# Multi-layer recurrent, attention and feed-forward network over 256 tokens

A Trainium2 kernel in Tile, and a series of changes to it. Each change is traced through the code, then its result is given.

`body` records every operation in a `Recorder`, and `emit` then issues them under a manual schedule, with tiles handed out by tag. Weight blocks arrive in `raw` tiles, and `split` turns each half chunk into a float32r high part by the scalar engine and a low remainder by the vector engine. Each product with these split weights is three matmuls into a PSUM bank: high by high and the two cross terms. Results are evicted, added into `x`, normalised, transposed by the tensor engine and written as high and low halves by `spread` for the next phase. Deferred turns queued with `later` are issued by `run_due` once `self.pe` reaches their time, or by `flush` just before a matmul reads their target.

## The inputs

The reference program's inputs, by name, type and shape:

~~~text
x: float32 [1, 256, 1024]
c: float32 [1, 1024]
mod_w: float32 [2, 1024, 6144]
mod_b: float32 [2, 6144]
norm_mix: float32 [2, 1024]
norm_ffn: float32 [2, 1024]
lru_w_in: float32 [1, 1024, 2560]
lru_conv_w: float32 [1, 4, 1280]
lru_conv_b: float32 [1, 1280]
lru_w_gates: float32 [1, 5, 256, 512]
lru_b_gates: float32 [1, 2, 1280]
lru_lambda: float32 [1, 1280]
lru_w_out: float32 [1, 1280, 1024]
kv_mod_w: float32 [1024, 2048]
kv_mod_b: float32 [2048]
kv_norm: float32 [1024]
w_kv: float32 [1024, 1024]
attn_w_q: float32 [1, 1024, 1024]
attn_w_o: float32 [1, 1024, 1024]
rel_bias: float32 [8, 32]
ffn_w_gate: float32 [2, 1024, 2816]
ffn_w_up: float32 [2, 1024, 2816]
ffn_w_down: float32 [2, 2816, 1024]
final_norm: float32 [1024]
p_2: float32 [2, 1, 256, 256]
positions_2: int32 [1, 256]
norm_gains_2: float32 [2, 8, 1024]
w_in_2: float32 [2, 1024, 1952]
q_norm_2: float32 [2, 256]
w_q_up_2: float32 [2, 256, 768]
kv_norm_2: float32 [2, 128]
w_kv_up_2: float32 [2, 128, 1024]
group_out_norm_2: float32 [2, 1024]
w_out_2: float32 [2, 1024, 1024]
ffn_gate_2: float32 [2, 2, 1024, 2816]
ffn_up_2: float32 [2, 2, 1024, 2816]
ffn_down_2: float32 [2, 2, 2816, 1024]
w_ple_2: float32 [2, 256, 1024]
w_ple_gate_2: float32 [2, 1024, 1024]
~~~

## The kernel

This version passes the check below. Parts that the changes do not touch are left out, as marked.

~~~python
import math
from bisect import insort
from contextlib import ExitStack
import numpy as np
import concourse.bass as bass
import concourse.bacc as bacc
import concourse.tile as tile
from concourse import mybir
from concourse.bass_utils import run_bass_kernel_spmd
FT = mybir.dt.float32
FR = mybir.dt.float32r
I32 = mybir.dt.int32
AF = mybir.ActivationFunctionType
OP = mybir.AluOpType
AX = mybir.AxisListType
P = 128
T = 256
D = 1024
KD = 8
LW = 1280
KL = 10
FF = 2816
KF = 22
CH = 16
EPS = 1e-6
MASKED = -1e30
GRP = 6
def rows(a, k, cols):
    return a[k * P:(k + 1) * P, cols]
def span(n):
    return slice(n * P, (n + 1) * P)
class Phase:
    def __init__(self, kind, order, src, nk):
        self.kind, self.order, self.src, self.nk = kind, order, src, nk
        self.base = None
def dense(nu, nk, src, first=GRP):
    first = min(first, nu)
    order = [(u, k) for k in range(nk) for u in range(first)]
    order += [(u, k) for u in range(first, nu) for k in range(nk)]
    return Phase("T", order, src, nk)
def inner(nu, nk, src):
    return dense(nu, nk, src, first=0)
def moving(nk, src, units=1, width=4):
    return Phase("V", [(n * width + u, k) for n in range(units) for k in range(nk) for u in range(width)], src, nk)
C1 = 256 + 128
C2 = C1 + 32
ROT = np.concatenate([np.arange(32), 16 + np.arange(16), np.arange(16)])
KR_COLS = C1 + np.concatenate([ROT, ROT])
def z_cols(u):
    if u in (4, 5):
        return span(u - 4)
    if u == 10:
        return slice(256, 384)
    if u == 11:
        return KR_COLS
    g, i = divmod(u, 6)
    return np.concatenate([C2 + (i // 2) * 512 + h * 64 + (i % 2) * 32 + np.arange(32) for h in range(4 * g, 4 * g + 4)])
def q_cols(h):
    return h * 96 + np.concatenate([np.arange(64), 64 + ROT])
def kn_cols(u):
    r = np.arange(64)
    return np.concatenate([(2 * u) * 128 + r, (2 * u + 1) * 128 + r])
def v_cols(u):
    r = np.arange(64)
    return np.concatenate([(2 * u) * 128 + 64 + r, (2 * u + 1) * 128 + 64 + r])
def gate_up(g, u, i):
    def src(a, n, k):
        j, c = divmod(n, 8)
        m = j * 4 + c % (4 if j < 5 else 2)
        return rows(a[u if c >= (4 if j < 5 else 2) else g][i], k, span(m))
    return moving(KD, src, 11)
def plan():
    ph = {}
    ph["lx"] = Phase("T", [(u, k) for k in range(4) for u in range(KL)]
                     + [(u, k) for v in range(0, KL, 2) for k in range(4, KD) for u in (v, v + 1)],
                     lambda a, u, k: rows(a["lru_w_in"][0], k, span(KL + u)), KD)
    ph["lg"] = Phase("T", [(h * 4 + u, k) for h in range(5) for u in range(4) for k in range(2)],
                     lambda a, n, k: rows(a["lru_w_gates"][0, n // 4], k, span(n % 4)), 2)
    ph["ly"] = inner(KL, KD, lambda a, u, k: rows(a["lru_w_in"][0], k, span(u)))
    ph["lo"] = moving(KL, lambda a, u, k: rows(a["lru_w_out"][0], k, span(u)), 1, 8)
    for l in range(2):
        if l == 1:
            ph["b1pl"] = moving(2, lambda a, u, k: rows(a["w_ple_2"][1], k, span(u)), 1, 8)
            ph["kv"] = moving(KD, lambda a, u, k: rows(a["w_kv"], k, span(4 + u)))
            ph["kk"] = dense(4, KD, lambda a, u, k: rows(a["w_kv"], k, span(u)))
            ph["aq"] = dense(KD, KD, lambda a, u, k: rows(a["attn_w_q"][0], k, span(u)))
            ph["ao"] = moving(KD, lambda a, u, k: rows(a["attn_w_o"][0], k, span(u)), 1, 8)
            ph["b0pl"] = moving(2, lambda a, u, k: rows(a["w_ple_2"][0], k, span(u)), 1, 8)
        ph[f"gu{l}"] = gate_up("ffn_w_gate", "ffn_w_up", l)
        ph[f"dn{l}"] = moving(KF, lambda a, u, k, l=l: rows(a["ffn_w_down"][l], k, span(u)), 1, 8)
    for l in range(2):
        ph[f"b{l}gu0"] = gate_up("ffn_gate_2", "ffn_up_2", (l, 0))
        ph[f"b{l}dn0"] = moving(KF, lambda a, u, k, l=l: rows(a["ffn_down_2"][l, 0], k, span(u)), 1, 8)
        ph[f"b{l}vd"] = moving(KD, lambda a, u, k, l=l: rows(a["w_in_2"][l], k, slice(C2 + 1024 + u * P, C2 + 1152 + u * P)))
        ph[f"b{l}za"] = dense(6, KD, lambda a, u, k, l=l: rows(a["w_in_2"][l], k, z_cols(u)))
        ph[f"b{l}zb"] = inner(6, KD, lambda a, u, k, l=l: rows(a["w_in_2"][l], k, z_cols(6 + u)))
        ph[f"b{l}kn"] = inner(4, 1, lambda a, u, k, l=l: rows(a["w_kv_up_2"][l], k, kn_cols(u)))
        ph[f"b{l}vm"] = moving(1, lambda a, u, k, l=l: rows(a["w_kv_up_2"][l], k, v_cols(u)))
        ph[f"b{l}q"] = inner(8, 2, lambda a, u, k, l=l: rows(a["w_q_up_2"][l], k, q_cols(u)))
        ph[f"b{l}o"] = moving(8, lambda a, u, k, l=l: rows(a["w_out_2"][l], (k + 4) % 8, span(u)), 1, 8)
        ph[f"b{l}gu1"] = gate_up("ffn_gate_2", "ffn_up_2", (l, 1))
        ph[f"b{l}dn1"] = moving(KF, lambda a, u, k, l=l: rows(a["ffn_down_2"][l, 1], k, span(u)), 1, 8)
        ph[f"b{l}pg"] = moving(8, lambda a, u, k, l=l: rows(a["w_ple_gate_2"][l], k, span(u)), 2)
    n = 0
    for p in ph.values():
        if p.kind == "V":
            n = -(-n // 8) * 8
        p.base = n
        n += len(p.order)
    return ph, n
PLAN, NBLK = plan()
NCH = -(-NBLK // CH)
# ... lines 113 to 119 left out
MODS = [("m", 0, 1), ("m", 0, 0), ("m", 0, 2), ("m", 0, 4), ("m", 0, 3), ("m", 0, 5),
        ("kv", 0, 0), ("kv", 0, 1),
        ("m", 1, 1), ("m", 1, 0), ("m", 1, 2), ("m", 1, 4), ("m", 1, 3), ("m", 1, 5)]
NMOD = len(MODS)
MOD_PE = (0, 1, 2, 3, 4)
MOD_ROW = (2, 5, 10, 13)
JOBS = [(0, 0), (1, 0), (0, 1), (1, 1), (3, 0), (4, 0), (3, 1), (4, 1), (2, 0), (2, 1)]
JOBS += [(v, 0) for v in (6, 7, 8, 9, 5, 10, 11, 12, 13)]
JOB_AT = [0, 0, 0, 0, 0, 0, 0, 0, 5, 5, 22, 26, 29, 32, 36, 42, 47, 52, 66]
MOD_PART = {}
for _v, _i in JOBS:
    MOD_PART[_v, _i] = sum(2 if v in MOD_PE else 4 for v, i in MOD_PART)
def mod_stream(a):
    out = []
    for v, i in MOD_PART:
# ... lines 135 to 138 left out
        else:
            w = w.T.reshape(4, 2, P, D)
        out.append(w.transpose(0, 2, 1, 3).reshape(-1, P, 2 * D))
    return np.ascontiguousarray(np.concatenate(out))
def vec_list(a):
    return [("nm", a["norm_mix"]), ("nf", a["norm_ffn"]), ("kn", a["kv_norm"]), ("fn", a["final_norm"]),
            ("cw", a["lru_conv_w"]), ("cb", a["lru_conv_b"]), ("bg", a["lru_b_gates"]), ("lam", a["lru_lambda"]),
            ("c", a["c"]), ("mb", a["mod_b"]), ("kmb", a["kv_mod_b"]), ("ng", a["norm_gains_2"]),
            ("qn", a["q_norm_2"]), ("kvn", a["kv_norm_2"]), ("go", a["group_out_norm_2"])]
VEC_SIZES = [("nm", 16), ("nf", 16), ("kn", 8), ("fn", 8), ("cw", 40), ("cb", 10), ("bg", 20), ("lam", 10),
             ("c", 8), ("mb", 96), ("kmb", 16), ("ng", 128), ("qn", 4), ("kvn", 2), ("go", 16), ("cst", 16)]
VOFF = {}
# ... lines 151 to 154 left out
NVEC = _n
# ... lines 156 to 169 left out
def buckets():
    d = np.arange(T)
    df = np.maximum(d, 1).astype(np.float32)
    large = 16 + (np.log(df / np.float32(16)) / np.float32(math.log(8.0)) * np.float32(16)).astype(np.int32)
    return np.where(d < 16, d, np.minimum(large, 31))
# ... lines 175 to 194 left out
    def __init__(self, tag=None, epoch=None):
        self.tag, self.epoch = tag, epoch
        self.log = []
        self.real = None
        self.users = 0
        self.free_at = 0.0
class View:
    def __init__(self, mem, base, dims, off, part, dtype, chain):
        self.mem, self.base, self.dims, self.off = mem, base, dims, off
        self.part, self.dtype, self.chain = part, dtype, chain
    @property
    def shape(self):
        return [self.part[1] - self.part[0]] + [n for n, _ in self.dims]
# ... lines 208 to 227 left out
    def bitcast(self, dt):
        return View(self.mem, self.base, self.dims, self.off, self.part, dt, self.chain + [("bitcast", dt)])
    def split(self, n):
        (size, st), = self.dims
        return View(self.mem, self.base, [(size // n, st * n), (n, st)], self.off, self.part, self.dtype,
                    self.chain + [("split", n)])
    def split_last(self, n):
        d0, (size, st) = self.dims
        return View(self.mem, self.base, [d0, (size // n, st * n), (n, st)], self.off, self.part, self.dtype,
                    self.chain + [("split_last", n)])
    def flat(self):
        n = self.dims[0][0] * self.dims[1][0]
        return View(self.mem, self.base, [(n, 1)], self.off, self.part, self.dtype, self.chain + [("flat", None)])
    def to_broadcast(self, shape):
        v = View(self.mem, self.base, self.dims, self.off, self.part, self.dtype, self.chain + [("bc", shape)])
        v.dims = [(n, st if st and m == n else (st if m == n else 0)) for (m, st), n in zip(self.dims, shape[1:])]
        return v
    def region(self):
        return self.part[0], self.part[1], self.off, self.off + sum((n - 1) * st for n, st in self.dims) + 1
# ... lines 247 to 262 left out
def overlap(a, b):
    return a[0] < b[1] and b[0] < a[1] and a[2] < b[3] and b[2] < a[3]
class Op:
    pass
class Clock:
    WINDOW = 4096 / 1.2e3
    def __init__(self):
        self.n, self.busy, self.warm = 0, 0.0, False
# ... lines 271 to 282 left out
class Recorder:
    LEAD = 130.0
    def __init__(self, nc):
        self.nc = nc
        self.ops = []
        self.slots, self.reserve, self.count = {}, {}, {}
        self.epochs = []
        self.late_slots = []
        self.idle = None
        for e in ("tensor", "vector", "scalar", "gpsimd", "sync"):
            setattr(self, e, Engine(self, e))
    def fixed(self, real, shape, dtype):
        m = Mem()
        m.real = real
        return self.view(m, lambda mem: mem.real, shape, dtype)
    def view(self, mem, base, shape, dtype, off=0):
        dims, st = [], 1
        for n in reversed(shape[1:]):
            dims.insert(0, (n, st))
            st *= n
        return View(mem, base, dims, off, (0, shape[0]), dtype, [])
    def placed(self, shape, dtype):
        m = Mem(epoch=len(self.epochs) - 1)
        self.epochs[-1].append((m, shape, dtype))
        return self.view(m, lambda mem: mem.real, shape, dtype)
    def slot_tag(self, tag, tiles, reserve=0):
        self.slots[tag] = [(0.0, i, lambda t=t: t) for i, t in enumerate(tiles)]
        self.reserve[tag] = reserve
        self.count[tag] = [0, set(), 0]
    def slot(self, tag, shape, dtype, wrap=None):
        m = Mem(tag)
        m.seq = self.count[tag][0]
        self.count[tag][0] += 1
        return self.view(m, (lambda mem: wrap(mem.real())) if wrap else (lambda mem: mem.real()), shape, dtype)
# ... lines 317 to 506 left out
TABLES = {AF.Exp: {"exp"}, AF.Tanh: {"exp", "sigmoid"}, AF.Sigmoid: {"sigmoid"}, AF.Sqrt: {"sqrt"}, AF.Sin: {"sin"}}
TABLE_LOAD = 1.28
def cost_of(eng, method, out, ins, kw):
# ... lines 510 to 512 left out
    if eng == "tensor":
# ... lines 514 to 517 left out
        if lhs.dtype == FR:
            return n / 2.4e3 + 0.0133, 0.15
        if m <= 64 and n == 512:
            return 0.3, 0.2
        return 4 * max(n / 2.4e3, 0.0535), 0.15
    if eng == "scalar":
        ptrs = sum(isinstance(kw.get(x), View) for x in ("scale", "bias"))
        return 0.15 + 0.83e-3 * n + 0.025 * ptrs + 0.19 * isinstance(kw.get("accum_out"), View), 0.15
    if eng == "vector":
# ... lines 527 to 530 left out
        if method == "tensor_tensor_scan":
            return 0.155 + 2.1e-3 * n, 0.2
        fast = method in ("tensor_scalar", "tensor_copy", "memset") and not any(v.mem.tag == "bank" for v in ins)
        return 0.155 + 0.08 * isinstance(kw.get("accum_out"), View) + (0.56e-3 if fast else 1.02e-3) * n, 0.2
    return 0.8, 0.3
class Engine:
    def __init__(self, rec, name):
        self.rec, self.name = rec, name
    def __getattr__(self, method):
        rec, name = self.rec, self.name
        def call(*args, after=None, slow=0.0, share=1, lead=1e9, **kw):
            out = kw.get("out", args[0] if args else None)
            writes = [v for v in (out, kw.get("accum_out")) if isinstance(v, View)]
            reads = [v for i, v in enumerate(args) if i and isinstance(v, View)]
            reads += [v for k, v in kw.items() if k not in ("out", "accum_out") and isinstance(v, View)]
            if method == "dma_start":
                v = writes[0] if writes else reads[0]
# ... lines 548 to 555 left out
            def fn():
                real = lambda v: v.real() if isinstance(v, View) else v
                getattr(getattr(rec.nc, name), method)(*[real(v) for v in args], **{k: real(v) for k, v in kw.items()})
# ... lines 559 to 562 left out
        return call
class Tall:
    def __init__(self, t):
        self.t, self.mem = t, t.mem
    def held(self, k, t, part):
        return self.t[:, k, part * T + t * P:part * T + (t + 1) * P]
    def moved(self, k, part):
        return self.t[:, k, part * T:(part + 1) * T]
    def shape(self, ps):
        return ps
class Halved:
    def __init__(self, t):
        self.t, self.mem = t, t.mem
    def held(self, k, t, part):
        return self.t[:, t, part, k * P:(k + 1) * P]
    def moved(self, k, part):
        return self.t[:, :, part, k * P:(k + 1) * P]
    def shape(self, ps):
        return ps.split(P)
class Program:
    TAIL = 5
    def __init__(self, tc, ins, out):
        self.tc, self.nc0, self.ins, self.out = tc, tc.nc, ins, out
        self.nc = Recorder(tc.nc)
    def run(self, stop=None):
        with ExitStack() as ctx:
            self.memory(ctx)
            self.body()
            ctx.enter_context(self.tc.manual_schedule())
            self.pools = ctx.enter_context(ExitStack())
            self.opened = -1
            self.nc.emit(self.enter)
    def memory(self, ctx):
        tc, rec = self.tc, self.nc
        self.keep = ctx.enter_context(tc.tile_pool(name="keep", bufs=1))
        psum = ctx.enter_context(tc.tile_pool(name="psum", bufs=1, space=bass.MemoryType.PSUM))
        dram = ctx.enter_context(tc.tile_pool(name="dram", bufs=1, space=bass.MemoryType.DRAM))
        for tag, n, shape, dt, reserve in (("raw", 4, [P, CH * P], FT, None), ("whi", 5, [P, CH * P // 2], FR, None),
                                           ("wlo", 5, [P, CH * P // 2], FR, None), ("xhl", 1, [P, 2, 2, D], FR, None),
                                           ("sm", 32, [P, KL], FT, 2), ("n", 11, [P, 512], FT, 2),
                                           ("rb", 1, [P, T], FT, None), ("acc", 4, [P, T], FT, None),
                                           ("macc", 3, [P, D], FT, None)):
            rec.slot_tag(tag, [self.keep.tile(shape, dt, name=f"{tag}{i}") for i in range(n)], reserve)
        rec.slot_tag("bank", [psum.tile([P, 512], FT, name=f"bank{i}") for i in range(8)], 1)
        self.scr = dram.tile([8, 384], FT, name="scr")
        self.pls = dram.tile([4, P, D], FT, name="pls")
        self.modr = dram.tile([4, D], FT, name="modr")
    def enter(self, e):
# ... lines 611 to 617 left out
        pool = self.part.enter_context(tc.tile_pool(name=f"part{e}", bufs=1))
        for i, (m, shape, dt) in enumerate(self.nc.epochs[e]):
            m.real = pool.tile(shape, dt, name=f"part{e}_{i}")
    def const(self, shape, name, dt=FT):
        return self.nc.fixed(self.keep.tile(shape, dt, name=name), shape, dt)
    def epoch(self):
        self.nc.epochs.append([])
    def tl(self, shape, dt=FT):
        return self.nc.placed([P] + list(shape), dt)
    def bank(self):
        return self.nc.slot("bank", [P, 512], FT)
    def tmp(self):
        return self.wide(T)
    def wide(self, n=512):
        return self.nc.slot("n", [P, 512], FT)[:, :n]
    def row(self):
        return self.nc.slot("macc", [P, D], FT)
    def small(self, w):
        return self.nc.slot("sm", [P, KL], FT)[:, :w]
    def acc_tile(self):
        return self.nc.slot("acc", [P, T], FT)
    def xhl(self):
        return Halved(self.nc.slot("xhl", [P, 2, 2, D], FR))
    def vec(self, name, i, n=1):
        o = VOFF[name] + i
        return self.vecs[:, o:o + n]
    def xn(self, t, h):
        return self.x[:, t, h * 512:(h + 1) * 512]
    def later(self, d, fn, mem=None, t=None, ks=()):
        self.pending.append((self.pe + d, fn, mem, t, ks))
    def run_due(self):
        due = [p for p in self.pending if p[0] <= self.pe]
        self.pending = [p for p in self.pending if p[0] > self.pe]
        for p in due:
            p[1]()
    def flush(self, mem, k, t):
        hit = lambda p: p[2] is mem and (t is None or p[3] == t) and (k is None or k in p[4])
        due = [p for p in self.pending if hit(p)]
        self.pending = [p for p in self.pending if not hit(p)]
        for p in due:
            p[1]()
    def prefetch(self, c):
        while self.n_raw <= min(c, NCH - 1):
# ... lines 661 to 664 left out
            while True:
# ... lines 666 to 670 left out
                if JOBS[self.n_job - 1][0] not in MOD_PE:
                    break
    def split(self, c):
        nc = self.nc
        while self.n_split <= min(c, 2 * NCH - 1):
            i = self.n_split
            self.prefetch(i // 2)
            n = CH * P // 2
            r = self.raw[i // 2][:, (i % 2) * n:(i % 2 + 1) * n]
            h, l = nc.slot("whi", [P, n], FR), nc.slot("wlo", [P, n], FR)
            step = n // 2 if self.fine else n
            for a in range(0, n, step):
                b = slice(a, a + step)
                nc.scalar.activation(h[:, b], r[:, b], AF.Copy)
                nc.vector.tensor_sub(l[:, b], r[:, b], h[:, b].bitcast(FT))
            self.w[i] = (h, l)
            self.n_split += 1
    def block(self, i, n=1):
        c, b = divmod(i, CH // 2)
        self.prefetch(c // 2 + 1)
        self.split(c + 1)
        h, l = self.w[c]
        return h[:, b * P:(b + n) * P], l[:, b * P:(b + n) * P]
# ... lines 694 to 700 left out
    def start_job(self):
        v, i = JOBS[self.n_job]
        self.n_job += 1
        if v in MOD_PE:
            return self.mod_pe(v, i)
        return self.mod_col(v)
    def mod_raw(self, v, i, part, slow, r=None):
        if r is None:
            r = self.nc.slot("raw", [P, CH * P], FT)
        self.nc.sync.dma_start(r, self.ins["wm"][MOD_PART[v, i] + part], slow=slow)
        return r
# ... lines 712 to 724 left out
    def mod_products(self, ps, raw, part):
        for s in range(4):
            k = part * 4 + s
            self.nc.tensor.matmul(ps[32 * s:32 * s + 32], self.cs[:, k:k + 1].to_broadcast([P, 32]),
                                  raw[:, s * 512:(s + 1) * 512], start=(part == 0), stop=(part == 1))
# ... lines 730 to 738 left out
    def mod_sums(self, v, i, ps):
        nc = self.nc
        acc = self.wide()
        nc.scalar.activation(acc, ps, AF.Copy)
        pt = self.bank()
        for j in range(4):
            nc.tensor.transpose(pt[:, j * P:(j + 1) * P], acc[:, j * P:(j + 1) * P], self.ident)
        m = self.small(4)
        nc.vector.tensor_reduce(m, pt.split(P)[:, :, ::32], axis=AX.X, op=OP.add)
        self.mod_done(v, m, 4 * i, 4)
# ... lines 749 to 771 left out
    def fixed_row(self, i):
        g, r = self.row(), self.ins["rows"]
        self.nc.gpsimd.dma_start(g, bass.AP(tensor=r.tensor, offset=r.offset + i * D, ap=[[0, P], [1, D]]))
        return g
    def mm3(self, ps, w, x, k, start, stop, shared=False):
        (wh, wl), mm = w, self.nc.tensor.matmul
        ps = x.shape(ps)
        kw = {"skip_group_check": True} if shared else {}
        mm(ps, wh, x.moved(k, 0), start=start, stop=False, **kw)
        mm(ps, wh, x.moved(k, 1), start=False, stop=False, **kw)
        mm(ps, wl, x.moved(k, 0), start=False, stop=stop, **kw)
        self.pe += 0.36
        self.run_due()
    def units(self, name, x, evict, each=1):
        for _ in self.steps(name, x, evict, each=each):
            pass
    def steps(self, name, x, evict, at=lambda k, u: k, each=1):
        p = PLAN[name]
        seen, ps, done = {}, {}, []
        for j, (u, k) in enumerate(p.order):
# ... lines 792 to 799 left out
            self.flush(x.mem, at(k, u), None)
            self.mm3(ps[u][:, :T], w, x, at(k, u), seen[u] == 1 and first, seen[u] == p.nk, each > 1)
            if seen[u] < p.nk:
                continue
            done.append(u)
            if each == 1 or all(seen.get(v, 0) == p.nk for v in range(u - u % each, u - u % each + each)):
                for v in done:
# ... lines 807 to 810 left out
    def natural(self, name, x, evict, unit=0, halves=1, tail=0, at=lambda k: k):
        p = PLAN[name]
        nk = p.nk
        cut = 0 if tail is None else nk - tail
        order = [(k, t, h) for k in range(cut) for t in range(2) for h in range(halves)]
        order += [(k, t, h) for t in range(2) for h in range(halves) for k in range(cut, nk)]
        ps, w = {}, {}
        mm = self.nc.tensor.matmul
        for k, t, h in order:
            if (k, h) not in w:
                w[k, h] = self.block(p.base + ((unit * nk + k) * halves + h) * 4, 4)
            if (t, h) not in ps:
                ps[t, h] = self.bank()
            self.flush(x.mem, at(k), t)
            (wh, wl), o = w[k, h], ps[t, h]
            mm(o, x.held(at(k), t, 0), wh, start=(k == 0), stop=False)
            mm(o, x.held(at(k), t, 0), wl, start=False, stop=False)
            mm(o, x.held(at(k), t, 1), wh, start=False, stop=(k == nk - 1))
            self.pe += 0.68
            if k == nk - 1:
                evict(t, h, o)
            self.run_due()
    def turned(self, t, src, outs, k0=0, by_scalar=False):
        self.spread(t, self.transposed(src), outs, k0, by_scalar)
    def transposed(self, src):
        xt = self.bank()[:, :src.shape[1]]
        for j in range(src.shape[1] // P):
            self.nc.tensor.transpose(xt[:, j * P:(j + 1) * P], src[:, j * P:(j + 1) * P], self.ident)
        return xt
    def spread(self, t, xt, outs, k0, by_scalar=False):
        nc = self.nc
        n = xt.shape[1] // P
        for dst, g, sh in outs:
            u = xt[:, :n * P]
            hi, lo = (dst.t[:, t, i, k0 * P:(k0 + n) * P] for i in range(2))
            cols = [(slice(j * P, (j + 1) * P), slice(k0 + j, k0 + j + 1)) for j in range(n)]
            if g is not None and sh is None:
                for a, k in cols:
                    nc.scalar.activation(hi[:, a], u[:, a], AF.Copy, scale=g[:, k])
                    nc.vector.scalar_tensor_tensor(lo[:, a], u[:, a], g[:, k], hi[:, a].bitcast(FT), op0=OP.mult,
                                                   op1=OP.subtract)
                continue
            if sh is not None:
                v = self.wide(n * P)
                if by_scalar:
                    for a, k in cols:
                        nc.scalar.activation(v[:, a], u[:, a], AF.Identity, scale=g[:, k], bias=sh[:, k])
                else:
                    bc = lambda c: c[:, k0:k0 + n, None].to_broadcast([P, n, P])
                    nc.vector.tensor_mul(v.split(P), u.split(P), bc(g))
                    nc.vector.tensor_add(v.split(P), v.split(P), bc(sh))
                u = v
            nc.scalar.activation(hi, u, AF.Copy)
            nc.vector.tensor_sub(lo, u, hi.bitcast(FT))
    def turn_x(self, t, srcs, outs, d):
        def go():
            for h in range(2):
                self.turned(t, srcs[h], outs, 4 * h, outs[0][2] is not None)
        for dst, _, _ in outs[:1]:
            self.later(d, go, dst.mem, t, range(KD))
    def sumsq(self, acc, src, first=False):
        nc = self.nc
        if first:
            nc.scalar.activation(acc, src, AF.Square)
        else:
            s = self.tmp()
            nc.scalar.activation(s, src, AF.Square)
            nc.vector.tensor_add(acc, acc, s)
    def squares(self, n):
        acc = (self.acc_tile(), self.acc_tile()) if n > 1 else (self.acc_tile(),)
        def add(k, src):
            if k == n - 1:
                self.sumsq(acc[-1], src, True)
            else:
                self.sumsq(acc[0], src, k == 0)
        return acc, add
    def rnorm(self, accs, rb=None, copy=True):
        nc = self.nc
        n = len(accs)
# ... lines 890 to 892 left out
        for i, (acc, f) in enumerate(accs):
            for t in range(2):
                for j, part in enumerate(acc):
                    o = nc.tensor.matmul(ps[:, 2 * i + t:2 * i + t + 1], part[:, t * P:(t + 1) * P],
                                         self.ones[:, 0:1], start=(first is None), stop=(j == len(acc) - 1),
                                         skip_group_check=True, after=first)
                    first = first or o
        for i, (acc, f) in enumerate(accs):
# ... lines 901 to 905 left out
        for i in range(2 * n):
            nc.tensor.transpose(pb[:, i * P:(i + 1) * P], r[:, i:i + 1].to_broadcast([P, P]), self.ident)
        if not copy:
            return r, pb[:, :2 * n * P]
        nc.scalar.activation(rb, pb[:, :2 * n * P], AF.Copy)
        return r, rb
    def rstd(self, ss, f, eps=EPS):
        nc = self.nc
        c, m, r = self.small(1), self.small(1), self.small(1)
        if isinstance(eps, View):
            nc.vector.scalar_tensor_tensor(c, ss[:, 0:1], f, eps, op0=OP.mult, op1=OP.add)
        else:
            nc.vector.tensor_scalar(c, ss[:, 0:1], f, eps, op0=OP.mult, op1=OP.add)
        nc.vector.scalar_tensor_tensor(m, ss[:, 1:2], f, c, op0=OP.mult, op1=OP.add)
        nc.gpsimd.tensor_tensor(r, m, self.mhalf[:, :1], op=OP.pow)
        return r, m
    def square(self, src, ss, h):
        self.nc.scalar.activation(self.wide(src.shape[1]), src, AF.Square, accum_out=ss[:, h:h + 1])
    def hilo(self, dst, src):
        nc = self.nc
        nc.scalar.activation(dst[:, :T], src, AF.Copy)
        nc.vector.tensor_sub(dst[:, T:], src, dst[:, :T].bitcast(FT))
    def hilo_scaled(self, dst, src, g):
        nc = self.nc
        nc.scalar.activation(dst[:, :T], src, AF.Copy, scale=g)
        nc.vector.scalar_tensor_tensor(dst[:, T:], src, g, dst[:, :T].bitcast(FT), op0=OP.mult, op1=OP.subtract)
    def add_gated(self, g, then):
        nc = self.nc
        ss = {}
        def evict(t, h, ps):
            v = self.wide()
            nc.vector.tensor_mul(v, ps, g[:, h * 512:(h + 1) * 512])
            nc.vector.tensor_add(self.xn(t, h), self.xn(t, h), v)
            if h == 0:
                ss[t] = self.small(2)
            self.square(self.xn(t, h), ss[t], h)
            if h == 1:
                then(t, ss[t])
        return evict
    def add_normed(self, g, f, then, eps=None):
        nc = self.nc
        ss, held = {}, {}
        def evict(t, h, ps):
            if h == 0:
                ss[t], held[t] = self.small(2), []
            self.square(ps, ss[t], h)
            v = self.wide()
            nc.vector.tensor_mul(v, ps, g[:, h * 512:(h + 1) * 512])
            held[t].append(v)
            if h == 1:
                self.add_scaled(t, held[t], self.rstd(ss[t], f, eps[t] if eps else EPS)[0], then)
        return evict
    def add_scaled(self, t, v, r, then):
        s2 = self.small(2)
        for i in range(2):
            self.nc.vector.scalar_tensor_tensor(self.xn(t, i), v[i], r, self.xn(t, i), op0=OP.mult, op1=OP.add)
            self.square(self.xn(t, i), s2, i)
        then(t, s2)
    def modulate(self, outs, d=3.4):
        return lambda t, ss: self.turn_x(t, self.normed(t, ss), outs, d)
    def normed(self, t, ss):
        r = self.rstd(ss, 1.0 / D)[0]
        srcs = []
        for h in range(2):
            v = self.wide()
            self.nc.vector.tensor_scalar(v, self.xn(t, h), r, None, op0=OP.mult)
            srcs.append(v)
        return srcs
    def gained(self, outs, d=3.6):
        self.r, self.mean = {}, {}
        r, mean = self.r, self.mean
        def then(t, ss):
            r[t], mean[t] = self.rstd(ss, 1.0 / D)
            self.turn_x(t, [self.xn(t, 0), self.xn(t, 1)], outs, d)
        return then
    def body(self):
        nc, ins = self.nc, self.ins
        self.raw, self.w = {}, {}
        self.n_raw = self.n_split = self.n_job = 0
        self.job = None
        self.fine = False
        self.pe, self.pending = 0.0, []
        self.mod_rows, self.mod_dram = {}, {}
        self.embedded = {}
        self.vecs = self.const([P, NVEC], "vecs")
        nc.scalar.dma_start(self.vecs, ins["vec"])
        self.x = self.const([P, 2, D], "x")
        for t in range(2):
            nc.scalar.dma_start(self.x[:, t], ins["x"][t], slow=3.0)
        self.ident = self.const([P, P], "ident")
        nc.gpsimd.dma_start(self.ident, ins["ident"])
        self.ones = self.const([P, P], "ones")
        nc.vector.memset(self.ones, 1.0).first = True
        self.halves = self.const([P, P], "halves")
        nc.vector.memset(self.halves, 0.5)
        nc.idle = lambda bank: self.nc0.tensor.matmul(bank[:, :P], self.ones.real(), self.ones.real(), start=True,
                                                      stop=True)
        self.mhalf = self.const([P, 8], "mhalf")
        nc.vector.memset(self.mhalf, -0.5)
        self.mods = self.const([P, 8 * NMOD], "mods")
        self.cs = self.const([P, 8], "cs")
        self.silu(self.cs, self.vec("c", 0, 8), self.small(8))
# ... lines 1008 to 1010 left out
    def silu(self, out, c, th):
        nc = self.nc
        nc.scalar.activation(th, c, AF.Tanh, scale=0.5)
        nc.vector.scalar_tensor_tensor(out, th, 1.0, c, op0=OP.add, op1=OP.mult)
        nc.vector.tensor_scalar(out, out, 0.5, None, op0=OP.mult)
    def block1(self):
# ... lines 1017 to 1027 left out
        for t in range(2):
            ss = self.small(2)
            for i in range(2):
                self.square(self.xn(t, i), ss, i)
            r = self.rstd(ss, 1.0 / D)[0]
            for i in range(2):
                v = self.wide()
                nc.vector.tensor_scalar(v, self.xn(t, i), r, None, op0=OP.mult)
                xt[t, i] = self.transposed(v)
        g, sh = (self.mods[:, v * 8:(v + 1) * 8] for v in range(2))
        def ready(i):
            for t in range(2):
                self.spread(t, xt[t, i], [(h, g, sh)], 4 * i, by_scalar=t == 1)
        ready(0)
        self.n_job = 8
# ... lines 1043 to 1078 left out
    def lru(self, h):
# ... lines 1080 to 1083 left out
        def conv(u, ps):
            cw = lambda k: self.vec("cw", k * KL + u)
            o = xc[:, u]
            nc.scalar.activation(o, ps[:, :T], AF.Identity, scale=cw(3), bias=self.vec("cb", u))
            for k in (2, 1, 0):
                s = 3 - k
# ... lines 1090 to 1093 left out
        def gates(n, ps):
            hd, u = divmod(n, 4)
            i = hd * 2 + u % 2
            if u < 2:
                sig.append(nc.scalar.activation(q[:, i], ps[:, :T], AF.Sigmoid, bias=self.vec("bg", i)))
                nc.scalar.activation(tt[:, i], q[:, i], AF.Tanh, scale=sp4[:, i:i + 1])
            else:
                g = self.tmp()
                sig.append(nc.scalar.activation(g, ps[:, :T], AF.Sigmoid, bias=self.vec("bg", KL + i)))
                nc.vector.tensor_mul(ig[:, i], g, xc[:, i])
        for _ in self.steps("lg", Tall(xch), gates, lambda k, u: (u // 4) * 2 + k):
            pass
        for i in range(KL):
            nc.scalar.activation(q[:, i], q[:, i], AF.Exp, scale=nsp8[:, i:i + 1], after=sig[-1])
            s = self.tmp()
            nc.vector.scalar_tensor_tensor(s, q[:, i], 1.0, tt[:, i], op0=OP.add, op1=OP.mult)
            nc.vector.scalar_tensor_tensor(ig[:, i], q[:, i], 1.0, ig[:, i], op0=OP.add, op1=OP.mult)
            nc.scalar.activation(q[:, i], s, AF.Copy, scale=-1.0, bias=1.0)
        zs, yh = xc, xch
        def gelu(u, ps):
            sq = self.tmp()
            nc.scalar.activation(sq, ps[:, :T], AF.Square)
            w = self.tmp()
            nc.vector.scalar_tensor_tensor(w, sq, 1.0 / 0.044715, ps[:, :T], op0=OP.add, op1=OP.mult)
            nc.scalar.activation(w, w, AF.Tanh, scale=math.sqrt(2.0 / math.pi) * 0.044715)
            nc.vector.scalar_tensor_tensor(zs[:, u], w, 1.0, ps[:, :T], op0=OP.add, op1=OP.mult)
        for u in self.steps("ly", h, gelu):
            if u == 0:
                nc.scalar.activation(tt, tt, AF.Sqrt, scale=0.25)
            i = u
            nc.vector.tensor_mul(ig[:, i], ig[:, i], tt[:, i])
            hs = self.tmp()
            nc.vector.tensor_tensor_scan(hs, q[:, i], ig[:, i], 0.0, op0=OP.mult, op1=OP.add)
            y = self.tmp()
            nc.vector.tensor_mul(y, hs, zs[:, i])
            self.hilo(yh[:, i], y)
        self.c_row()
        gate = self.mod("m", 0, 2)
        h = self.xhl()
        through = [b.flat()[:, :CH * P] for b in (tt, ig, q, xc)]
        parts = [(v, i, part) for i in range(2) for v in (3, 4) for part in range(2)]
        raw = {}
        def load(n):
            for x in parts[len(raw):n]:
                raw[x] = self.mod_raw(*x, 0.0, through[len(raw)] if len(raw) < 4 else None)
        load(4)
        srcs = {}
        def then(t, ss):
            srcs[t] = self.normed(t, ss)
        self.natural("lo", Tall(yh), self.add_gated(gate, then), halves=2, tail=self.TAIL)
        load(8)
        out = [(h, *(self.mods[:, v * 8:(v + 1) * 8] for v in (3, 4)))]
        for i in range(2):
            for v in (3, 4):
                ps = self.bank()
                for part in range(2):
                    self.mod_products(ps, raw[v, i, part], part)
                self.mod_sums(v, i, ps)
            if i == 0:
                self.turned(0, srcs[0][0], out, 0, True)
        for t, i in ((0, 1), (1, 0), (1, 1)):
            self.turned(t, srcs[t][i], out, 4 * i, True)
        return h
    def hidden(self, name, h, r=None):
        nc = self.nc
        hid = Halved(self.tl([2, 2, FF], FR))
        gg = {}
        def put(j, t, v, n):
            self.later(1.3, lambda: self.turned(t, v, [(hid, None, None)], 4 * j), hid.mem, t, range(4 * j, 4 * j + n))
        def evict(unit):
            j, up = divmod(unit, 2)
            col = lambda t: r[t] if r else None
            def gate(t, ps):
                n = ps.shape[1]
                v = self.wide(n)
                if r:
                    hr = self.small(1)
                    nc.vector.tensor_scalar(hr, r[t], 0.5, None, op0=OP.mult)
                    nc.scalar.activation(v, ps, AF.Tanh, scale=hr)
                else:
                    nc.scalar.activation(v, ps, AF.Tanh, scale=0.5)
                nc.vector.scalar_tensor_tensor(v, v, 1.0, ps, op0=OP.add, op1=OP.mult)
                return v
            def product(t, v, ps):
                if r:
                    nc.vector.scalar_tensor_tensor(v, ps, r[t], v, op0=OP.mult, op1=OP.mult)
                else:
                    nc.vector.tensor_mul(v, v, ps)
            def go(t, h, ps):
                if unit == 10:
                    v = gate(t, ps[:, :T])
                    product(t, v, ps[:, T:])
                    put(j, t, v, 2)
                elif up:
                    v = gg.pop(t)
                    product(t, v, ps)
                    put(j, t, v, 4)
                else:
                    gg[t] = gate(t, ps)
            return go
        for unit in range(11):
            self.natural(name, h, evict(unit), unit, tail=None if unit == 0 else 0)
        return hid
    def ffn1(self, l, h):
# ... lines 1198 to 1204 left out
        if l == 0:
            self.moba_memory()
            then = self.modulate([(h, self.mod("kv", 0, 1), self.mod("kv", 0, 0)),
                                  (self.hq, self.mod("m", 1, 1), self.mod("m", 1, 0))], 9.5)
            out = h, self.hq
        else:
            fn = self.fixed_row(8)
            after = self.gained([(h, self.gain(0, 0), None)])
            out = h
            def then(t, ss):
                r = self.rstd(ss, 1.0 / D)[0]
                s2 = self.small(2)
                for i in range(2):
                    nc.vector.scalar_tensor_tensor(self.xn(t, i), self.xn(t, i), r, fn[:, i * 512:(i + 1) * 512],
                                                   op0=OP.mult, op1=OP.mult)
                    self.square(self.xn(t, i), s2, i)
                after(t, s2)
        self.natural(f"dn{l}", hid, self.add_gated(gate, then), halves=2, tail=self.TAIL)
        return out
    def attention(self, q, k, v, bias, scale, o):
        nc = self.nc
        ps = self.bank()
# ... lines 1227 to 1248 left out
    def weighted(self, *heads):
        mm, n = self.nc.tensor.matmul, len(heads)
        for o, v, w in heads:
            mm(o, v(0), w[:, :T], start=True, stop=False, skip_group_check=True, share=n)
        for o, v, w in heads:
            mm(o[:, P:], v(1), w[:, T:], start=False, stop=True, skip_group_check=True, share=n)
# ... lines 1255 to 1281 left out
    def c_row(self):
        self.crow = self.fixed_row(9)
        self.silu(self.crow, self.crow, self.row())
    def moba_memory(self):
        self.epoch()
        self.bias, self.kT, self.vn, self.qT = self.tl([8, T]), self.tl([4, T]), self.tl([2, 512]), self.tl([8, T])
        self.hq, self.oh = Halved(self.tl([2, 2, D], FR)), self.tl([KD, 2 * T], FR)
# ... lines 1289 to 1293 left out
        def keep(dst):
            return lambda u, ps: nc.scalar.activation(dst[:, u], ps, AF.Copy)
# ... lines 1296 to 1300 left out
            def o(v, w):
                ps.append(self.bank())
                self.weighted((ps[0][:, :T], v, w))
# ... lines 1304 to 1367 left out
    def gain(self, l, n):
        return self.vec("ng", l * 64 + n * 8, 8)
    def ffn2(self, l, i, h):
# ... lines 1371 to 1383 left out
        return h
    def attend(self, ps, v, bias, scale, om):
        nc = self.nc
        s = []
# ... lines 1388 to 1417 left out
    def mixer(self, l, h):
# ... lines 1419 to 1513 left out
        def q_up(u, ps):
            nc.vector.tensor_mul(qa[:, u], ps[:, :T], lt)
        def k_up(u, ps):
            for s in range(2):
                a = slice(64 * s, 64 * s + 64)
                nc.vector.tensor_mul(ka[:64, 2 * u + s], ps[a, :T], lr[a, T:])
        def values(dst, scale):
            return lambda t, _, ps: nc.scalar.activation(dst[:, t, :, :64], ps.split(64), AF.Copy, scale=scale(t))
        def stream():
# ... lines 1523 to 1591 left out
IN_SHAPES = {"ws": (NCH, P, CH * P), "wm": (4 * NMOD, P, 2 * D), "vec": (P, NVEC), "x": (2, P, D),
             "pt": (P, 4, T), "pos": (1, T), "rel": (33, 8), "onehot": (33, 384), "masks": (P, 2 * T),
             "ident": (P, P), "flip": (P, P), "rows": (10, D)}
OUT_SHAPE = (T, D)
# ... lines 1596 to 1613 left out
def kernel(**inputs):
# ... lines 1615 to 1617 left out
    ins = {k: nc.dram_tensor(f"in_{k}_dram", s, I32 if k == "pos" else FT, kind="ExternalInput").ap()
           for k, s in IN_SHAPES.items()}
    out = nc.dram_tensor("out_0_dram", OUT_SHAPE, FT, kind="ExternalOutput").ap()
# ... lines 1621 to 1625 left out
~~~

## The check

Each version is built for the chip and then run in the instruction-level simulator with its race detector on. The run must end, and the outputs must be finite and agree with the reference within bounds. A version can fail by a data race (a PSUM bank conflict among them), a semaphore race, a deadlock, NaN or inf, wrong values, a read of memory that it has not written, or a refusal by the build. The simulator fills memory that was never written with NaN and refuses most reads of bytes that still belong to an earlier tile. Tile gives a tile its slot at its first write; tiles of one tag take their slots in the order in which the code first writes them, while other ready work may be reordered; a deadlock over slots is found when the kernel is built.

## Change 1, to the kernel above

~~~diff
--- before.py
+++ after.py
@@ -1148,11 +1148,9 @@
                 ps = self.bank()
                 for part in range(2):
                     self.mod_products(ps, raw[v, i, part], part)
+                    self.pe += 1.06
+                    self.run_due()
                 self.mod_sums(v, i, ps)
-            if i == 0:
-                self.turned(0, srcs[0][0], out, 0, True)
-        for t, i in ((0, 1), (1, 0), (1, 1)):
-            self.turned(t, srcs[t][i], out, 4 * i, True)
         return h
     def hidden(self, name, h, r=None):
         nc = self.nc
~~~

The change drops the four `self.turned` calls that follow the products for `("m", 0, 3)` and `("m", 0, 4)` in `lru`, and advances `self.pe` and calls `self.run_due()` after each `mod_products`. Two things are to be checked: whether work run by `run_due` leaves the open accumulation in `ps` intact, and whether every part of `h` is written before `hidden` reads it.

`mod_products` opens four strips of `ps` with `start=(part == 0)` and closes them with `stop=(part == 1)`. A turn issued by `run_due` in between would transpose into its own view from `self.bank()`, and that view takes another tile, because `ps` is still to be read by `mod_sums`. The Trainium skill's PSUM page says that a first matmul clears written-bits only in its own bank, so the sums in `ps` survive.

`lru` takes `h = self.xhl()`, and `then` does only `srcs[t] = self.normed(t, ss)`, which queues nothing. Each dropped `self.turned` call filled `hi` and `lo` of `h` for one `t` and four of its eight column blocks, so the four covered all of it. Now `srcs` and `out` are built and go unused, and `run_due` has no turn for `h`.

In `hidden`, `natural` reads `x.held(at(k), t, 0)` of that `h`. Tag `xhl` has one tile, allocated once in `memory`, so the matmuls take what an earlier holder left there instead of the modulated norm of the updated `x`.

Verdict: it gives wrong values.

Result: the version gave wrong values.

~~~text
output 0 (1, 256, 1024): relative error 1.006e+00 (under 2e-2 is asked for); farthest at (0, 4, 148): -2.722163677215576 for 10.764203071594238
~~~

## Change 2, to the kernel above

~~~diff
--- before.py
+++ after.py
@@ -842,24 +842,21 @@
         n = xt.shape[1] // P
         for dst, g, sh in outs:
             u = xt[:, :n * P]
+            bc = lambda c: c[:, k0:k0 + n, None].to_broadcast([P, n, P])
+            if by_scalar:
+                v = self.wide(n * P)
+                for j in range(n):
+                    a = slice(j * P, (j + 1) * P)
+                    nc.scalar.activation(v[:, a], u[:, a], AF.Identity, scale=g[:, k0 + j:k0 + j + 1],
+                                         bias=sh[:, k0 + j:k0 + j + 1])
+                u = v
+            elif g is not None:
+                v = self.wide(n * P)
+                nc.vector.tensor_mul(v.split(P), u.split(P), bc(g))
+                u = v
+            if sh is not None and not by_scalar:
+                nc.vector.tensor_add(u.split(P), u.split(P), bc(sh))
             hi, lo = (dst.t[:, t, i, k0 * P:(k0 + n) * P] for i in range(2))
-            cols = [(slice(j * P, (j + 1) * P), slice(k0 + j, k0 + j + 1)) for j in range(n)]
-            if g is not None and sh is None:
-                for a, k in cols:
-                    nc.scalar.activation(hi[:, a], u[:, a], AF.Copy, scale=g[:, k])
-                    nc.vector.scalar_tensor_tensor(lo[:, a], u[:, a], g[:, k], hi[:, a].bitcast(FT), op0=OP.mult,
-                                                   op1=OP.subtract)
-                continue
-            if sh is not None:
-                v = self.wide(n * P)
-                if by_scalar:
-                    for a, k in cols:
-                        nc.scalar.activation(v[:, a], u[:, a], AF.Identity, scale=g[:, k], bias=sh[:, k])
-                else:
-                    bc = lambda c: c[:, k0:k0 + n, None].to_broadcast([P, n, P])
-                    nc.vector.tensor_mul(v.split(P), u.split(P), bc(g))
-                    nc.vector.tensor_add(v.split(P), v.split(P), bc(sh))
-                u = v
             nc.scalar.activation(hi, u, AF.Copy)
             nc.vector.tensor_sub(lo, u, hi.bitcast(FT))
     def turn_x(self, t, srcs, outs, d):
~~~

The change rewrites `spread` so that a gain without a shift is multiplied into a `wide` tile by the vector engine, with one shared `hi`/`lo` ending for all cases. Two things are to be checked: whether the added tiles of tag `n` can always get a slot in the order written, and whether `hi` and `lo` receive the same scaled and shifted values for every `g`, `sh` and `by_scalar`.

Tag `n` has 11 tiles, 2 of them reserved. A gain without a shift now takes one `wide` tile per entry, written by `tensor_mul` and last read by `nc.vector.tensor_sub(lo, u, hi.bitcast(FT))` in the same pass. `gained` passes `self.xn(t, 0)` and `self.xn(t, 1)`, slices of `self.x`, as sources, so its queued turns hold no `n` tile. Beside such a turn `add_normed` keeps two tiles in `held[t]` and `square` one, which makes at most four live there. The new tile's readers depend on nothing recorded after them, so it can be released.

With neither operand, `u` stays the bank and is split as it was. With `g` alone, `v` is the product, `hi` its rounded copy and `lo` the remainder. With both, the vector path multiplies and then adds in `v`. `by_scalar` applies `scale` and `bias` in one activation, and `not by_scalar` skips the add. `turn_x` sets that flag from `outs[0][2] is not None`, and `ready` and `lru` pass both operands, so `sh` exists there.

Verdict: it passes the check.

Result: the version passed the check.

## Change 3, to the kernel above

~~~diff
--- before.py
+++ after.py
@@ -581,6 +581,7 @@
         return ps.split(P)
 class Program:
     TAIL = 5
+    BORDER = 8.0
     def __init__(self, tc, ins, out):
         self.tc, self.nc0, self.ins, self.out = tc, tc.nc, ins, out
         self.nc = Recorder(tc.nc)
@@ -962,15 +963,15 @@
             self.square(self.xn(t, i), s2, i)
         then(t, s2)
     def modulate(self, outs, d=3.4):
-        return lambda t, ss: self.turn_x(t, self.normed(t, ss), outs, d)
-    def normed(self, t, ss):
-        r = self.rstd(ss, 1.0 / D)[0]
-        srcs = []
-        for h in range(2):
-            v = self.wide()
-            self.nc.vector.tensor_scalar(v, self.xn(t, h), r, None, op0=OP.mult)
-            srcs.append(v)
-        return srcs
+        def then(t, ss):
+            r = self.rstd(ss, 1.0 / D)[0]
+            srcs = []
+            for h in range(2):
+                v = self.wide()
+                self.nc.vector.tensor_scalar(v, self.xn(t, h), r, None, op0=OP.mult)
+                srcs.append(v)
+            self.turn_x(t, srcs, outs, d)
+        return then
     def gained(self, outs, d=3.6):
         self.r, self.mean = {}, {}
         r, mean = self.r, self.mean
@@ -1137,22 +1138,17 @@
             for x in parts[len(raw):n]:
                 raw[x] = self.mod_raw(*x, 0.0, through[len(raw)] if len(raw) < 4 else None)
         load(4)
-        srcs = {}
-        def then(t, ss):
-            srcs[t] = self.normed(t, ss)
+        then = self.modulate([(h, *(self.mods[:, v * 8:(v + 1) * 8] for v in (3, 4)))], self.BORDER)
         self.natural("lo", Tall(yh), self.add_gated(gate, then), halves=2, tail=self.TAIL)
         load(8)
-        out = [(h, *(self.mods[:, v * 8:(v + 1) * 8] for v in (3, 4)))]
         for i in range(2):
             for v in (3, 4):
                 ps = self.bank()
                 for part in range(2):
                     self.mod_products(ps, raw[v, i, part], part)
+                    self.pe += 1.06
+                    self.run_due()
                 self.mod_sums(v, i, ps)
-            if i == 0:
-                self.turned(0, srcs[0][0], out, 0, True)
-        for t, i in ((0, 1), (1, 0), (1, 1)):
-            self.turned(t, srcs[t][i], out, 4 * i, True)
         return h
     def hidden(self, name, h, r=None):
         nc = self.nc
~~~

The change folds `normed` into `modulate`, and has `lru` queue the turns into `h` with delay `BORDER`, advancing `self.pe` and calling `run_due` after each `mod_products`. Two things are to be checked: whether every `self.mods` column a queued turn reads is written by `mod_sums` before that turn is issued, and whether the `n` tiles held by queued turns leave slots for `mod_sums`.

A queued turn reads `self.mods` columns of 3 as `scale` and of 4 as `bias`, since `outs[0][2] is not None` makes it `by_scalar`. `mod_sums` hands these to `mod_done` four at a time, in four calls. `block1` set `self.n_job = 8`, which skips the entries (3, 0) to (4, 1) of `JOBS` and leaves them to this loop.

Call `self.pe` P when `then(0, ...)` queues its turn for P + 8.0. The rest of `lo` is t = 1: two halves of five tail steps, 10 × 0.68 = 6.8. Part 0 of the first product brings P + 7.86, and part 1 brings P + 8.92. That `run_due` issues the turn for both halves before the first `mod_sums`. Its activations are recorded ahead of every writer of those columns, so nothing makes them wait.

For the `n` tiles, queued turns hold two sources for each `t`, which is 4; one `wide` in `spread` and `acc` in `mod_sums` make 6 of 11. Slots suffice, but the turn reads columns of `mods` that nothing has written yet.

Verdict: it reads memory that it has not written, or goes out of bounds.

Result: the version read memory that it had not written, or went out of bounds.

~~~text
RuntimeError: Attempt to read data for sbuf tensor mods_146 (id: 78) accessed memory that's uninitialized
~~~
